# A change to a kernel

A Trainium2 kernel in raw Bass. Each change is traced through the code before it is run; then its result is given, and at the end why.

## The inputs

From the reference program:

~~~python
D_MODEL = 1024
BATCH = 1
SEQ = 256
DEPTH = 2
D_FF = 2816
NORM_EPS = 1e-6
LRU_WIDTH = 512
LRU_HEADS = 8
LRU_HEAD_DIM = LRU_WIDTH // LRU_HEADS
LRU_CONV_WIDTH = 4
LRU_C = 8.0
MLA_HEADS = 8
QK_NOPE_DIM = 64
QK_ROPE_DIM = 32
V_HEAD_DIM = 64
Q_LORA_RANK = 384
KV_LORA_RANK = 256
ROPE_THETA = 10000.0
Q_BLOCK = 128
CONV_CH = 512
CONV_WIDTH = 31
N_BRANCH = 3
IN_A = 2 * LRU_WIDTH
IN_B = Q_LORA_RANK + KV_LORA_RANK + QK_ROPE_DIM
IN_C = 2 * CONV_CH
IN_G = N_BRANCH * D_MODEL
D_IN = IN_A + IN_B + IN_C + IN_G
MAX_POS_OFFSET = 4096
HEAD_DIM = 64
FOX_HEADS = 4
NSA_HEADS = 8
NSA_KV_GROUPS = 2
DIL_HEADS = 4
MIX_WIDTH = (FOX_HEADS + NSA_HEADS + DIL_HEADS) * HEAD_DIM
DIL_PATTERNS = ((128, 1), (512, 4), (2048, 16))
ROPE_THETA_2 = 500000.0
ROPE_DIM = HEAD_DIM // 4
CMP_BLOCK = 32
CMP_STRIDE = 16
CMP_HIDDEN = 4 * HEAD_DIM
SEL_BLOCK = 64
SEL_TOPK = 16
NSA_WINDOW = 512
CONV_WIDTH_2 = 3
RMS_EPS = 1e-6
NEG_INF = -1e30
FORCE_SCORE = 1e9
N_IN = sum(IN_SPLITS)
def setup_inputs(seed=0):
    out = dict(first_inputs(seed))
    for name, value in second_inputs(seed + 1).items():
        if name != "x":
            out[name + "_2"] = value
    return out
def setup_inputs(seed=0):
    import zlib
    import numpy as np
    out = dict(_drawn_inputs(seed))
    spreads = {}
    factors = {'ffn1_norm': 3.328,
     'lru_b_gate': 32.303,
     'q_norm': 8.0,
     'kv_norm': 5.043,
     'conv_ln_g': 2.842,
     'ffn2_norm': 3.959,
     'b_nsa_gate_2': 8.0,
     'cmp_pos_k_2': 4.987,
     'conv_b_2': 4.937,
     'conv_ln_b': 5.925,
     'conv_b_out': 3.657}
    for name, (base, spread) in spreads.items():
        noise = np.random.default_rng([zlib.crc32(name.encode()), seed]).standard_normal(out[name].shape)
        drawn = base * np.exp(spread * noise) if base else spread * noise
        out[name] = __import__('jax').numpy.asarray(drawn.astype(out[name].dtype))
    for name, factor in factors.items():
        out[name] = (out[name] * factor).astype(out[name].dtype)
    return out
~~~

## The kernel

This version passes the check below. Parts that the changes do not touch are left out, as marked.

~~~python
import concourse.bass as bass
from concourse import mybir
from contextlib import ExitStack
import numpy as np
F32 = mybir.dt.float32
F32R = mybir.dt.float32r
I32 = mybir.dt.int32
ACT = mybir.ActivationFunctionType
ALU = mybir.AluOpType
AX = mybir.AxisListType
T = 256
P = 128
D = 1024
KT = D // P
DEPTH = 2
FF = 2816
FT = FF // P
HALF = FT // 2
BLOCK = P * P
RAW_SLOTS = 2
SPLIT_SLOTS = 4
AHEAD = 3
# ... lines 23 to 26 left out
RAW_UNITS1 = 2
# ... lines 28 to 31 left out
FFN_UNITS = [16] * FT + [HALF] * (2 * KT)
UNIT_ORDER1 = ([("pa", i) for i in range(4)]
# ... lines 34 to 37 left out
               + [("O", i) for i in range(5)])
# ... lines 39 to 44 stand in the diff
QKV_HEADS, NOPE, ROPE, VD = 8, 64, 32, 64
MLA_SCALE = (NOPE + ROPE) ** -0.5
CONV_TAPS, LRU_TAPS = 31, 4
def columns(fields):
    at, out = 0, {}
# ... lines 50 to 59 left out
def first_steps():
# ... lines 61 to 73 left out
    for u in range(8):
        s.append(("B", u))
        if u == MU_AFTER:
# ... lines 77 to 89 stand in the diff
    def __init__(self, steps, freer=FREER, fixed=FIXED_BANK):
        self.mark, self.bank, self.freer = {}, {}, {}
        marks = 0
        self.freed_until, main, last, self.before = {"a": 0, "v": 0}, 0, {}, {}
        for kind, i in steps:
# ... lines 95 to 126 left out
        self.marks, self.last = marks, last
class Signal:
    def __init__(self, sem, per, ahead=0):
        self.sem, self.per, self.ahead = sem, per, ahead
# ... lines 131 to 138 left out
    last = {("lr", 0): ("li", 1), ("uq", 0): ("uq", 1), ("uq", 2): ("uq", 3), ("uk", 0): ("uv", 1)}
# ... lines 140 to 154 left out
KC, VC, NQ, KS, KW, FQ, FK, DQ, DK, FGATE = 0, 1, 2, 6, 7, 8, 10, 12, 14, 16
# ... lines 156 to 165 left out
MIX2_BESIDE = {0: [("R", 0), ("f", 8)], 1: [("win", 0), ("va", 0)], 2: [("win", 1), ("va", 1)], 3: [("win", 2), ("f", 4)], 4: [("win", 3)],
               5: [("win", 4), ("f", 5)], 7: [("ca", 0), ("cmp", 0)], 8: [("ca", 1), ("cmp", 1)], 9: [("ct", 0)],
# ... lines 168 to 174 stand in the diff
    values = lambda n: ("W" if n in LAST_OF_TILE else "V", n)
# ... lines 176 to 188 left out
WIN = 2 * 512 + 96
# ... lines 190 to 192 left out
UNITS2 = [8 if u == ("f", 8) else UNIT_BLOCKS2[u[0]] for u in UNIT_ORDER2] + FFN_UNITS
# ... lines 194 to 205 left out
CONST2, NCONST2 = columns([("perm", P), ("dil", 384), ("pick", FOX_HEADS * P), ("cmp_bias", 2 * SLOT), ("cmp_keep", 2 * SLOT),
# ... lines 207 to 212 stand in the diff
    with ExitStack() as ctx:
        def sbuf(name, shape, dt=F32, stack=ctx):
            return stack.enter_context(nc.sbuf_tensor(name, shape, dt))
        raw = sbuf("raw", [P, RAW_SLOTS, 16 * P])
        w_hi = sbuf("w_hi", [P, SPLIT_SLOTS, 16 * P], F32R)
        w_lo = sbuf("w_lo", [P, SPLIT_SLOTS, 16 * P], F32R)
        x = sbuf("x", [P, KT, T])
        h_hi = sbuf("h_hi", [P, KT, T], F32R)
        h_lo = sbuf("h_lo", [P, KT, T], F32R)
        const = sbuf("const", [P, NCONST])
        vec = sbuf("vec", [P, NVEC])
        scr = sbuf("scr", [P, KT, T])
        sq = sbuf("sq", [P, 2, T])
        acc = sbuf("acc", [P, T])
        std = sbuf("std", [P, T])
        rinv = sbuf("rinv", [P, T + 2])
# ... lines 229 to 242 left out
        with ExitStack() as phase:
# ... lines 244 to 250 left out
            conv = sbuf("conv", [P, 4, T], F32, phase)
            derived = sbuf("derived", [P, 64], F32, phase)
            probs1 = sbuf("probs1", [P, 2, 384], F32, phase)
            probs_t1 = sbuf("probs_t1", [P, 2, 384], F32, phase)
# ... lines 255 to 277 stand in the diff
        key_pe = q1[:, 5]
# ... lines 279 to 309 left out
        banks = [ctx.enter_context(nc.psum_tensor(f"bank{b}", [P, 512], F32)) for b in range(8)]
        def col(name, n=0, at=VEC1, rows=slice(0, P)):
            return vec[rows, at[name] + n:at[name] + n + 1]
        def signal(name, per=0, ahead=0):
            return Signal(ctx.enter_context(nc.semaphore(name)), per, ahead)
# ... lines 315 to 326 left out
            def out(self, group):
                return banks[self.g.bank[group]] if group in self.g.bank else None
            def done(self, layer, group, more=0):
                return self.done_sem(layer, self.g.mark[group] + more)
            def bank_free(self, layer, group):
                before = self.g.before[group]
                wrapped = before is None
                before = before or self.g.last[self.g.bank[group]]
                who, n = self.g.freer[before]
                s = self.freed[who]
                return s(layer, n - s.per) if wrapped else s(layer, n)
# ... lines 338 to 349 left out
            def freed_sem(self, group):
                return self.freed[self.g.freer[group][0]].sem
            def taken(self, layer, group, more=0):
                who, n = self.g.freer[group]
                return self.freed[who](layer, n + more)
        work1 = Work("1", layer_steps1())
# ... lines 356 to 373 left out
        n1 = Norms("1", 3, 3)
# ... lines 375 to 382 left out
        rate_ready = signal("rate_ready", 1)
# ... lines 384 to 412 stand in the diff
        m_hi_ready = signal("m_hi_ready", KT)
        m_split = signal("m_split", KT)
        max_ready = signal("max_ready", QKV_HEADS)
# ... lines 416 to 422 stand in the diff
        n2 = Norms("2", 4, 2)
# ... lines 424 to 454 left out
        hid2_made = signal("hid2_made", FT)
# ... lines 456 to 461 stand in the diff
                sp.wait_ge(stream.lo_ready.sem, more + (s - RAW_SLOTS + 1))
            sp.dma_start(raw[:, s % RAW_SLOTS, 0:n], src).then_inc(stream.raw_full[s % RAW_SLOTS].sem, 16)
        def split_hi(act, s, more=0, half=0):
            n, before = stream.units[s] * P, s - SPLIT_SLOTS
            act.wait_ge(stream.raw_full[s % RAW_SLOTS].sem, half * 16 + 16 * (s // RAW_SLOTS + 1))
# ... lines 467 to 473 stand in the diff
                act.wait_ge(stream.raw_full[s % RAW_SLOTS].sem, 16 * (s // RAW_SLOTS + 1))
                act.wait_ge(*work.done_sem(l, mark))
            at = slice(half * half_n, (half + 1) * half_n)
            act.activation(w_hi[:, s % SPLIT_SLOTS, at], raw[:, s % RAW_SLOTS, at],
                           ACT.Copy).then_inc(stream.hi_ready.sem if half else half_hi_ready.sem, 1)
        def split_lo_part(dve, l, s, half):
            half_n = stream.units[s] * P // 2
            at = slice(half * half_n, (half + 1) * half_n)
            if half:
                dve.wait_ge(stream.hi_ready.sem, s + 1)
            else:
                dve.wait_ge(*half_hi_ready(l, 2))
            last = dve.tensor_tensor(w_lo[:, s % SPLIT_SLOTS, at], raw[:, s % RAW_SLOTS, at],
                                     w_hi[:, s % SPLIT_SLOTS, at].bitcast(F32), ALU.subtract)
# ... lines 488 to 495 stand in the diff
            pe.wait_ge(stream.lo_ready.sem, more + (s + 1))
# ... lines 497 to 499 left out
            def until(self, s):
                while self.next <= min(s, self.units - 1):
                    self.one(self.next)
                    self.next += 1
        def product(pe, out, s, block, x_hi, x_lo, start, stop, skip=False):
            hi = w_hi[:, s % SPLIT_SLOTS, block * P:block * P + P]
            lo = w_lo[:, s % SPLIT_SLOTS, block * P:block * P + P]
            pe.matmul(out, hi, x_hi, start=start, stop=False, skip_group_check=skip)
            pe.matmul(out, hi, x_lo, start=False, stop=False, skip_group_check=skip)
            return pe.matmul(out, lo, x_hi, start=False, stop=stop, skip_group_check=skip)
# ... lines 510 to 528 left out
        def by_tiles(pe, work, l, groups, tile_ready, tile_used=None, stat_after=None, stat=None):
            outs = [(work.out(g)[:, half * T:half * T + T], s, half) for g, s in groups for half in range(2)]
            for k in range(KT):
# ... lines 532 to 540 left out
                if tile_used is not None and k < KT - 1:
# ... lines 542 to 547 stand in the diff
            pe.matmul(out, x_hi, hi, start=start, stop=False)
            pe.matmul(out, x_lo, hi, start=False, stop=False)
            return pe.matmul(out, x_hi, lo, start=False, stop=stop)
        def norm_pe(pe, work, nm, l, n, tokens=False):
            pe.wait_ge(*nm.sq_summed(l, KT * n + KT))
            pe.wait_ge(*work.bank_free(l, ("stat", n)))
# ... lines 554 to 570 left out
        def norm_act_root(act, work, nm, l, n, into, width=T, loaded=False):
# ... lines 572 to 577 left out
        def gain1(l, n, t):
            return const[:, bass.ds(t + (CONST["gain1"] + KT * (3 * l + n)), 1)]
# ... lines 580 to 591 left out
        def true_high(act, nm, l, gain, work, last_raw, beside=None):
            for t in range(KT):
                if t == KT // 2 and beside is not None:
                    beside()
                act.wait_ge(*nm.x_scaled(l, t + 1))
                act.wait_ge(*(nm.raw_used(l, t + 1) if t < KT - 1 else work.done(l, last_raw)))
                act.activation(h_hi[:, t], scr[:, t], ACT.Identity, scale=gain(t)).then_inc(nm.true_hi_ready.sem, 1)
# ... lines 599 to 784 left out
        def load_loop(sp, src, at, count, skip=0):
# ... lines 786 to 813 left out
        def softmax_act_exp(act, probs, row, parity, ready, signal_):
# ... lines 815 to 817 left out
            act.activation(probs[:, parity, P:384], probs[:, parity, P:384], ACT.Exp,
                           bias=row[:, 8 * parity + 1:8 * parity + 2],
# ... lines 820 to 830 left out
        def softmax_act_norm(act, probs, row, parity, ready, signal_):
            act.wait_ge(*ready)
            act.activation(probs[:, parity, 0:P], probs[:, parity, 0:P], ACT.Identity,
                           scale=row[:, 8 * parity + 4:8 * parity + 5])
            act.activation(probs[:, parity, P:384], probs[:, parity, P:384], ACT.Identity,
                           scale=row[:, 8 * parity + 5:8 * parity + 6]).then_inc(signal_.sem, 1)
        UNIT_OF = {u: n for n, u in enumerate(UNIT_ORDER1)}
        for u, same in ((("lr", 1), ("lr", 0)), (("li", 0), ("lr", 0)), (("li", 1), ("lr", 0)), (("uq", 1), ("uq", 0)),
                        (("uq", 3), ("uq", 2)), (("uk", 1), ("uk", 0)), (("uv", 0), ("uk", 0)), (("uv", 1), ("uk", 0))):
            UNIT_OF[u] = UNIT_OF[same]
# ... lines 841 to 846 stand in the diff
            weights_ready(pe, at1 + 1)
            by_tiles(pe, work, l, [(("pa", i), at1 + i) for i in range(2)], lambda k: n1.h_ready(l, KT + k + 1), n1.raw_used,
                     3, lambda: norm_pe(pe, work, n1, l, 1))
            weights_ready(pe, at1 + 2)
            by_tiles(pe, work, l, [(("pa", 2), at1 + 2)], lambda k: n1.true_ready(l, k + 1))
            for kind, i in STEPS1[3:]:
# ... lines 853 to 882 left out
                if kind == "V":
                    pe.wait_ge(*work.taken(l, ("T", 2 * i + 1)))
                    pe.wait_ge(*work.bank_free(l, g))
                    if i == 0:
                        pe.wait_ge(*work.taken(l, ("uv", 1)))
                    for e in range(2):
                        h = 2 * i + e
                        last = values_pe(pe, out[64 * e:64 * e + 64, 0:T],
# ... lines 891 to 933 stand in the diff
                    for half, k in order:
# ... lines 935 to 939 left out
        def lam_root_act(act, l):
            act.wait_ge(*lam_ready(l, 1))
            act.activation(derived[:, 28:32], derived[:, 24:28], ACT.Exp, scale=-1.0).then_inc(lam_exp.sem, 1)
        def mixer1_act(act, l, split):
            work, at1 = work1, LAYER1_AT[l] + MIX1_AT
            for kind, i in EVAC1:
# ... lines 946 to 958 stand in the diff
                        t, src = 2 * i + half, out[:, half * T:half * T + T]
# ... lines 960 to 964 left out
                    last.then_inc(work.freed_sem(g), 1)
                    if i == 1:
                        act.preload_act_table_set(SIGMOID)
                    if i == 2:
                        act.wait_ge(*ratio_ready(l, 1))
                        act.activation(r_g[:], r_g[:], ACT.Exp, scale=0.5).then_inc(root_ready.sem, 1)
                elif kind == "stat_lat":
                    split.until(at1 + UNIT_OF["pc", 0] + AHEAD)
                    act.wait_ge(*work.done(l, g))
                    act.activation(lat_acc[:, 0:T], out[:, 0:T], ACT.Ln, scale=1.0 / 384, bias=eps_col)
# ... lines 975 to 986 stand in the diff
                elif kind == "pa":
                    if i < RAW_UNITS1:
                        act.wait_ge(*work.taken(l, g))
                        act.activation(pad_r[:, i, LRU_TAPS - 1:], pad_r[:, i, LRU_TAPS - 1:], ACT.Identity, bias=col("b_pa", i))
                        act.activation(gelu[:, i], gelu[:, i], ACT.Gelu_apprx_tanh, bias=col("b_pa", 4 + i)).then_inc(pa_ready.sem, 1)
                    else:
                        act.wait_ge(*work.done(l, g))
                        act.activation(pad_r[:, i, LRU_TAPS - 1:], out[:, 0:T], ACT.Identity, bias=col("b_pa", i))
                        act.activation(gelu[:, i], out[:, T:2 * T], ACT.Gelu_apprx_tanh,
                                       bias=col("b_pa", 4 + i)).then_inc(work.freed_sem(g), 1)
# ... lines 997 to 1013 left out
                elif kind in ("lr", "li"):
                    act.wait_ge(*work.done(l, g))
                    into, bias = (r_g, "lru_br") if kind == "lr" else (i_g, "lru_bi")
# ... lines 1017 to 1020 left out
                    if g == ("li", 1):
# ... lines 1022 to 1030 left out
                        act.activation(ratio, r_g[:], ACT.Ln, scale=-2.0, bias=tiny_col)
# ... lines 1032 to 1037 stand in the diff
                    act.wait_ge(*work.done(l, g))
# ... lines 1039 to 1047 stand in the diff
                    if n >= 2:
                        act.wait_ge(*merge_step(l, n - 1))
                    last = act.activation(gate[:, i % 2], out[:, 0:T], ACT.Tanh, scale=0.5,
                                          bias=derived[:, BRANCH_VEC[kind] + i:BRANCH_VEC[kind] + i + 1])
                    if kind == "C":
                        act.activation(y_b[:, i % 2], out[:, T:2 * T], ACT.Identity,
# ... lines 1054 to 1062 stand in the diff
                    act.activation(std[:], out[:, 0:T], ACT.Ln, scale=1.0 / 512, bias=eps_col)
                    act.drain().then_inc(work.freed_sem(g), 1)
                    act.activation(std[:], std[:], ACT.Exp, scale=-0.5).then_inc(ln_std.sem, 1)
# ... lines 1066 to 1074 stand in the diff
                elif kind == "O":
# ... lines 1076 to 1106 left out
            yield
# ... lines 1108 to 1114 stand in the diff
                for pair, j in ((pair, j) for pair in range(2) for j in range(CONV_TAPS)):
# ... lines 1116 to 1128 left out
            def low_merged(i):
                dve.wait_ge(*m_hi_ready(l, i + 1))
                dve.tensor_tensor(m_lo[:, i], merged[:, i], m_hi[:, i].bitcast(F32), ALU.subtract).then_inc(m_split.sem, 1)
            def convolve(n):
                for _ in range(n):
                    next(tap, None)
# ... lines 1135 to 1141 stand in the diff
                        lam = vec[:, VEC1["lam"]:VEC1["lam"] + 4]
                        dve.tensor_scalar(derived[:, 36:40], lam, -1.0, None, ALU.mult)
# ... lines 1144 to 1150 stand in the diff
                        dve.drain()
                        dve.tensor_tensor(derived[:, 40:44], derived[:, 40:44], derived[:, 36:40], ALU.add)
# ... lines 1153 to 1161 stand in the diff
                    for j in range(LRU_TAPS):
                        w = col("lru_w", LRU_TAPS * i + j)
                        if j == 0:
                            dve.tensor_scalar(xa[:, i], pad_r[:, i, 0:T], w, col("lru_b", i), ALU.mult, ALU.add)
                        else:
                            dve.drain()
# ... lines 1168 to 1176 stand in the diff
                    dve.tensor_tensor(i_g[:], i_g[:], xa[:], ALU.mult)
# ... lines 1178 to 1184 stand in the diff
                    dve.drain()
                    dve.tensor_tensor(xa[:], xa[:], gelu[:], ALU.mult).then_inc(ya_made.sem, 1)
                elif kind == "stat_lat":
                    split.until(at1 + UNIT_OF["pc", 0] + AHEAD)
                    dve.wait_ge(*lat_std(l, 1))
                    for t in range(5):
                        gain = col("q_norm", t) if t < 3 else col("kv_norm", t - 3)
# ... lines 1192 to 1201 stand in the diff
                                             ALU.add, ALU.mult).then_inc(work.freed_sem(g), 1)
# ... lines 1203 to 1225 left out
                elif kind == "S":
# ... lines 1227 to 1237 stand in the diff
                        dve.wait_ge(*gate_ready(l, i + 1))
# ... lines 1239 to 1245 stand in the diff
                            low_merged(i - 1)
                        dve.wait_ge(*work.taken(l, g))
                        dve.scalar_tensor_tensor(sq[:, i % 2], gate[:, i % 2], 1.0, y_b[:, i % 2], ALU.add, ALU.mult)
                    else:
                        dve.wait_ge(*gate_ready(l, KT + i + 1))
                        dve.scalar_tensor_tensor(sq[:, i % 2], gate[:, i % 2], 1.0, out[:, T:2 * T], ALU.add,
                                                 ALU.mult).then_inc(work.freed_sem(g), 1)
                    dve.drain()
                    dve.tensor_tensor(merged[:, i], merged[:, i], sq[:, i % 2], ALU.add).then_inc(merge_step.sem, 1)
# ... lines 1255 to 1265 stand in the diff
                    dve.drain()
                    dve.tensor_tensor(conv[:], conv[:], std[:].unsqueeze(1).to_broadcast([P, 4, T]),
                                      ALU.subtract).then_inc(centred.sem, 1)
# ... lines 1269 to 1644 left out
            dve.drain().then_inc(work2.freed_sem(("O", i)), 1)
# ... lines 1646 to 1781 left out
        def packed(w, units, at, l, count=1):
# ... lines 1783 to 1785 left out
        block = ctx.enter_context(nc.Block())
# ... lines 1787 to 1837 left out
        def _(act):
# ... lines 1839 to 1847 left out
            for l in range(DEPTH):
                at = LAYER1_AT[l]
                split.until(at + FFN_AHEAD - 1)
                norm_act_root(act, work1, n1, l, 0, rinv)
# ... lines 1852 to 1858 stand in the diff
                split.until(at + FFN1_AT + FFN_AHEAD - 1)
# ... lines 1860 to 1956 left out
        for half in range(2):
# ... lines 1958 to 1965 left out
    pa, pb, pc, pg = np.split(w, [1024, 1696, 2720], axis=1)
    key = np.concatenate([np.zeros((D, 64), w.dtype), pe_swapped(pb[:, 640:672])], axis=1)
    lat = np.concatenate([pb[:, 0:640], key], axis=1)
    uq = i["w_uq"][l].reshape(384, QKV_HEADS, NOPE + ROPE)
    uq = np.concatenate([uq[..., :NOPE], pe_swapped(uq[..., NOPE:])], axis=-1)
    ukv = i["w_ukv"][l].reshape(256, QKV_HEADS, NOPE + VD)
    uk = np.ascontiguousarray(ukv[..., :NOPE]).reshape(256, -1)
    uv = np.ascontiguousarray(ukv[..., NOPE:]).reshape(256, -1)
# ... lines 1974 to 1982 left out
    for kind, n in UNIT_ORDER1:
# ... lines 1984 to 1995 left out
        elif kind in branches:
# ... lines 1997 to 2011 left out
    by = dict(b_pb=cols(np.concatenate([b[1024:1664], kpe])), b_pc=cols(b[1696:2720]), b_pa=cols(b[0:1024]),
              b_gate=cols(b[2720:]), lru_b=cols(i["lru_conv_b"][l]),
              lru_w=i["lru_conv_w"][l].T.reshape(4, P, LRU_TAPS).transpose(1, 0, 2).reshape(P, -1),
              lru_br=cols(np.ascontiguousarray(gb[:, 0:64]).ravel()), lru_bi=cols(np.ascontiguousarray(gb[:, 64:128]).ravel()),
              lam=cols(i["lru_lambda"][l]), q_norm=cols(i["q_norm"][l]), kv_norm=cols(i["kv_norm"][l]),
              dw_w=i["conv_dw_w"][l].T.reshape(4, P, CONV_TAPS).transpose(1, 0, 2).reshape(P, -1),
# ... lines 2018 to 2027 left out
    freq, phase = np.zeros((P, 1)), np.zeros((P, 1))
# ... lines 2029 to 2057 left out
    for kind, n in UNIT_ORDER2:
        if kind == "f":
            out.append(tiles_of(tiles, F_TILES[n]))
        elif kind in ("va", "vb"):
            out.append(unit(tile_blocks((va if kind == "va" else vb)[512 * n:512 * n + 512])))
        elif kind in ("ca", "cmp"):
# ... lines 2064 to 2071 left out
    by = dict(norm1=cols(i["attn_post_norm_2"][l]),
              norm3=cols(i["ffn_post_norm_2"][l]),
              b_forget=np.concatenate([i["b_forget_2"][l], np.zeros(P - FOX_HEADS, np.float32)])[:, None],
              b_nsa=np.tile(i["b_nsa_gate_2"][l][None], (P, 1)), pos_k=pos(i["cmp_pos_k_2"][l]), pos_v=pos(i["cmp_pos_v_2"][l]),
              w2k=tile_blocks(i["cmp_w2_k_2"][l]), w2v=tile_blocks(i["cmp_w2_v_2"][l]),
              conv_w=np.concatenate([cols(i["conv_w_2"][l, tap]) for tap in range(3)], axis=1), conv_b=cols(i["conv_b_2"][l]))
# ... lines 2078 to 2125 left out
~~~

## The check

Each version is built for the chip and then run in the instruction-level simulator with its race detector on. The run must end, and the outputs must be finite and agree with the reference within bounds. A version can fail by a data race, a semaphore race, a deadlock, NaN or inf, wrong values, a read of memory that it has not written, or a refusal by the build. The simulator fills memory that was never written with NaN and refuses most reads of bytes that still belong to an earlier tile.

## Change 1, to the kernel above

~~~diff
--- before.py
+++ after.py
@@ -39,6 +39,7 @@
 UNIT_BLOCKS1 = dict(pa=16, pb=16, lr=8, pc=16, uq=12, uk=16, A=12, B=12, C=12, O=16)
 MIX1_UNITS = [8 if u in (("O", 3), ("O", 4)) else UNIT_BLOCKS1[u[0]] for u in UNIT_ORDER1]
 UNITS1 = FFN_UNITS + MIX1_UNITS + FFN_UNITS
+PARTED1 = [dict(lr=0, uq=0, uk=0, A=8, B=8, C=8).get(u[0], n) for u, n in zip(UNIT_ORDER1, MIX1_UNITS)]
 MIX1_AT = len(FFN_UNITS)
 FFN1_AT = MIX1_AT + len(MIX1_UNITS)
 assert len(UNITS1) % SPLIT_SLOTS == 0
@@ -77,13 +78,18 @@
             s.append(("stat_mu", 0))
         if u == LN_AFTER:
             s.append(("stat_ln", 0))
-    return s + [("C", t) for t in range(8)] + [("O", i) for i in range(5)]
-MU_AFTER, LN_AFTER = 4, 6
+    for t in range(8 + GATES_AHEAD):
+        if t < 8:
+            s.append(("Cg", t))
+        if t >= GATES_AHEAD:
+            s.append(("C", t - GATES_AHEAD))
+    return s + [("O", i) for i in range(5)]
+MU_AFTER, LN_AFTER, GATES_AHEAD = 6, 7, 2
 STEPS1 = first_steps()
-EVAC1 = list(STEPS1)
+EVAC1 = [g for g in STEPS1 if g[0] != "Cg"]
 EVAC1.remove(("stat_lat", 0))
 EVAC1.insert(EVAC1.index(("pc", 0)), ("stat_lat", 0))
-FREER = dict(pb="a", pc="v", pa="a", stat_lat="a", uq="v", uk="a", uv="a", lr="a", li="a", S="v", T="a", V="v",
+FREER = dict(pb="a", pc="v", pa="a", stat_lat="a", uq="v", uk="a", uv="a", lr="a", li="a", S="v", T="a", V="a",
              A="v", C="a", B="v", O="v", stat_mu="v", stat_ln="a", stat="a", up="v", down="v") | {("pa", 0): "v", ("pa", 1): "v"}
 FIXED_BANK = dict(stat_lat=7, stat_mu=7, stat_ln=7, stat=7, T=6, V=7)
 class Groups:
@@ -168,7 +174,7 @@
                10: [("f", 6), ("c2", 0)], 11: [("cum", 0)], 12: [("SC", 0), ("f", 7)], 13: [("cum", 1), ("R", 6)],
                14: [("R", 7), ("TC", 0)], 16: [("J", 0)], 17: [("K", 0)], 18: [("K", 1)], 20: [("J", 1)], 21: [("K", 2)], 23: [("K", 3)],
                25: [("K", 4)], 27: [("K", 5)]}
-NOT_ON_PE = ("win",)
+NOT_ON_PE = ("win", "Cg")
 PROBS2 = 4
 def second_steps():
     s = list(MIX2_FIRST)
@@ -207,6 +213,7 @@
                            ("own", NSA_HEADS)])
 NVEC = max(NVEC1, NVEC2)
 ALL_UNITS = UNITS1 * DEPTH + UNITS2 * DEPTH
+PARTED = (FFN_UNITS + PARTED1 + FFN_UNITS) * DEPTH + UNITS2 * DEPTH
 LAYER1_AT = [l * len(UNITS1) for l in range(DEPTH)]
 LAYER2_AT = [DEPTH * len(UNITS1) + l * len(UNITS2) for l in range(DEPTH)]
 def build(nc, io):
@@ -255,23 +262,17 @@
             row1 = sbuf("row1", [P, 16], F32, phase)
             with ExitStack() as early:
                 lat = sbuf("lat", [P, 5, T], F32, early)
-                lat_hi = sbuf("lat_hi", [P, 5, T], F32R, early)
-                lat_lo = sbuf("lat_lo", [P, 5, T], F32R, early)
-            cv_hi = sbuf("cv_hi", [P, 4, T], F32R, phase)
-            cv_lo = sbuf("cv_lo", [P, 4, T], F32R, phase)
-            o1_hi = sbuf("o1_hi", [P, 4, T], F32R, phase)
-            o1_lo = sbuf("o1_lo", [P, 4, T], F32R, phase)
+                w_lat = sbuf("w_lat", [P, 22 * P], F32, early)
+            o1 = sbuf("o1", [P, 4, T], F32, phase)
+            sbuf("rest", [P, 3, 4, T], F32, phase)
             pad_r = sbuf("pad_r", [P, 4, T + LRU_TAPS - 1], F32, phase)
             gelu = sbuf("gelu", [P, 4, T], F32, phase)
             xa = sbuf("xa", [P, 4, T], F32, phase)
             a_t = sbuf("a_t", [P, 4, T], F32, phase)
             i_g = sbuf("i_g", [P, 4, T], F32, phase)
+            w_whole = sbuf("w_whole", [P, SPLIT_SLOTS * 4 * P], F32, phase)
             with ExitStack() as early:
-                xa_hi = sbuf("xa_hi", [P, 4, T], F32R, early)
-                xa_lo = sbuf("xa_lo", [P, 4, T], F32R, early)
                 r_g = sbuf("r_g", [P, 4, T], F32, early)
-            ya_hi = sbuf("ya_hi", [P, 4, T], F32R, phase)
-            ya_lo = sbuf("ya_lo", [P, 4, T], F32R, phase)
             gate = sbuf("gate", [P, 2, T], F32, phase)
             y_b = sbuf("y_b", [P, 2, T], F32, phase)
         rope_t = a_t[:].rearrange("p (e f) t -> p e (f t)", e=2)
@@ -384,29 +385,23 @@
         pa_ready = signal("pa_ready", RAW_UNITS1)
         lat_std = signal("lat_std", 1)
         lat_normed = signal("lat_normed", 1)
-        lat_hi_ready = signal("lat_hi_ready", 1)
-        lat_split = signal("lat_split", 1)
         key_turned = signal("key_turned", 1)
         key_rope_ready = signal("key_rope_ready", 1)
         q_nope_ready = signal("q_nope_ready", 4)
         q_ready = signal("q_ready", 4)
         sig_ready = signal("sig_ready", 4)
         xa_ready = signal("xa_ready", 1)
-        xa_hi_ready = signal("xa_hi_ready", 1)
-        xa_split = signal("xa_split", 1)
         decay_ready = signal("decay_ready", 1)
         ratio_ready = signal("ratio_ready", 1)
         root_ready = signal("root_ready", 1)
+        root_used = signal("root_used", 1)
         ya_made = signal("ya_made", 1)
-        ya_hi_ready = signal("ya_hi_ready", 1)
-        ya_split = signal("ya_split", 1)
         conv_ready = signal("conv_ready", 1)
         centred = signal("centred", 1)
         centred_sq = signal("centred_sq", 1)
         ln_std = signal("ln_std", 1)
         ln_made = signal("ln_made", 1)
-        cv_hi_ready = signal("cv_hi_ready", 1)
-        cv_split = signal("cv_split", 1)
+        cv_made = signal("cv_made", 1)
         gate_ready = signal("gate_ready", 16)
         merge_step = signal("merge_step", 24)
         x_mixed = signal("x_mixed", KT)
@@ -416,7 +411,6 @@
         exp_ready = signal("exp_ready", QKV_HEADS)
         sums_ready = signal("sums_ready", QKV_HEADS)
         probs_ready = signal("probs_ready", QKV_HEADS)
-        o_hi_ready = signal("o_hi_ready", 4)
         work2 = Work("2", layer_steps2(), FREER2, FIXED_BANK2)
         stream = Stream(ALL_UNITS, [(work1, l, mark) for l in range(DEPTH) for mark in used_marks1(work1.g.mark)]
                         + [(work2, l, mark) for l in range(DEPTH) for mark in used_marks2(work2.g.mark)])
@@ -456,6 +450,20 @@
         silu2_ready = signal("silu2_ready", FT)
         hid2_hi_ready = signal("hid2_hi_ready", FT)
         hid2_ready = signal("hid2_ready", FT)
+        LAT_BLOCKS = 10
+        def unit_kind(s):
+            return UNIT_ORDER1[s % len(UNITS1) - MIX1_AT]
+        def whole_part(s, block, blocks):
+            unit = unit_kind(s)
+            if unit == ("uk", 0):
+                return scr[:].rearrange("p k t -> p (k t)")[:, block * P:(block + blocks) * P]
+            if unit == ("uq", 2) and block >= LAT_BLOCKS:
+                return sq[:, 0, (block - LAT_BLOCKS) * P:(block - LAT_BLOCKS + blocks) * P]
+            if unit[0] == "uq":
+                at = block + (12 if unit[1] else 0)
+                return w_lat[:, at * P:(at + blocks) * P]
+            at = (4 * (s % SPLIT_SLOTS) if PARTED[s] else 0) + block
+            return w_whole[:, at * P:(at + blocks) * P]
         def load_unit(sp, s, src, more=0):
             n = stream.units[s] * P
             if s >= RAW_SLOTS:
@@ -467,7 +475,16 @@
             if before >= 0:
                 work, l, mark = stream.used[before]
                 act.wait_ge(*work.done_sem(l, more + mark))
-            act.activation(w_hi[:, s % SPLIT_SLOTS, 0:n], raw[:, s % RAW_SLOTS, 0:n], ACT.Copy).then_inc(stream.hi_ready.sem, 1)
+            parted = PARTED[s] * P
+            if parted:
+                last = act.activation(w_hi[:, s % SPLIT_SLOTS, 0:parted], raw[:, s % RAW_SLOTS, 0:parted], ACT.Copy)
+            if parted < n:
+                count = (n - parted) // P
+                cut = LAT_BLOCKS if unit_kind(s) == ("uq", 2) else count
+                last = act.activation(whole_part(s, 0, cut), raw[:, s % RAW_SLOTS, parted:parted + cut * P], ACT.Copy)
+                if cut < count:
+                    last = act.activation(whole_part(s, cut, count - cut), raw[:, s % RAW_SLOTS, parted + cut * P:n], ACT.Copy)
+            last.then_inc(stream.hi_ready.sem, 1)
         def split_hi_part(act, s, half):
             n, half_n, (work, l, mark) = stream.units[s] * P, stream.units[s] * P // 2, stream.used[s - SPLIT_SLOTS]
             if half == 0:
@@ -488,8 +505,11 @@
             if half:
                 last.then_inc(stream.lo_ready.sem, 1)
         def split_lo(dve, s, more=0):
-            n = stream.units[s] * P
+            n = PARTED[s] * P
             dve.wait_ge(stream.hi_ready.sem, more + (s + 1))
+            if n == 0:
+                dve.sem_inc(stream.lo_ready.sem, 1)
+                return
             dve.tensor_tensor(w_lo[:, s % SPLIT_SLOTS, 0:n], raw[:, s % RAW_SLOTS, 0:n],
                               w_hi[:, s % SPLIT_SLOTS, 0:n].bitcast(F32), ALU.subtract).then_inc(stream.lo_ready.sem, 1)
         def weights_ready(pe, s, more=0):
@@ -542,6 +562,8 @@
                     last.then_inc(tile_used.sem, 1)
                 if k == stat_after:
                     stat()
+        def whole_product(pe, out, s, block, y, start, stop):
+            return pe.matmul(out, whole_part(s, block, 1), y, start=start, stop=stop)
         def tokens_product(pe, out, s, at, width, x_hi, x_lo, start, stop):
             hi = w_hi[:, s % SPLIT_SLOTS, at:at + width]
             lo = w_lo[:, s % SPLIT_SLOTS, at:at + width]
@@ -841,6 +863,7 @@
         BRANCH_VEC = dict(A=0, C=16, B=8)
         O_TILES = [(0, 1), (2, 3), (4, 5), (6,), (7,)]
         LAST_OUTPUTS = ("O", 3), ("O", 4)
+        LAST_GATES = ("C", 6), ("C", 7)
         def mixer1_pe(pe, l):
             work, at1 = work1, LAYER1_AT[l] + MIX1_AT
             work.wait_banks_free(pe, l, [("pa", i) for i in range(3)])
@@ -891,43 +914,45 @@
                                          [v1[:, m, h * VD:(h + 1) * VD] for m in range(2)], probs_t1, e)
                     last.then_inc(work.done_sem.sem, 1)
                     continue
-                weights_ready(pe, s)
-                pe.wait_ge(*work.bank_free(l, g))
+                if kind == "Cg":
+                    weights_ready(pe, at1 + UNIT_OF["C", i])
+                    pe.wait_ge(*work.bank_free(l, ("C", i)))
+                    for k in range(KT):
+                        product(pe, work.out(("C", i))[:, 0:T], at1 + UNIT_OF["C", i], k, h_hi[:, k], h_lo[:, k], k == 0, k == KT - 1)
+                    continue
+                if kind != "C":
+                    weights_ready(pe, s)
+                    pe.wait_ge(*work.bank_free(l, g))
                 if kind in ("pb", "pc", "pa"):
                     for half in range(2):
                         for k in range(KT):
                             last = product(pe, out[:, half * T:half * T + T], s, half * KT + k, h_hi[:, k], h_lo[:, k],
                                            k == 0, k == KT - 1)
                 elif kind == "uq":
-                    pe.wait_ge(*lat_split(l, 1))
+                    pe.wait_ge(*lat_normed(l, 1))
                     for half in range(2):
                         for k in range(3):
-                            last = product(pe, out[:, half * T:half * T + T], s, 6 * (i % 2) + 3 * half + k, lat_hi[:, k],
-                                           lat_lo[:, k], k == 0, k == 2)
+                            last = whole_product(pe, out[:, half * T:half * T + T], s, 6 * (i % 2) + 3 * half + k, lat[:, k], k == 0, k == 2)
                 elif kind == "uk":
                     for half in range(2):
                         for k in range(2):
-                            last = product(pe, out[:, half * T:half * T + T], s, 4 * i + 2 * half + k, lat_hi[:, 3 + k],
-                                           lat_lo[:, 3 + k], k == 0, k == 1)
+                            last = whole_product(pe, out[:, half * T:half * T + T], s, 4 * i + 2 * half + k, lat[:, 3 + k], k == 0, k == 1)
                 elif kind == "uv":
                     for k in range(2):
-                        last = tokens_product(pe, out[:, 0:512], s, 8 * P + 512 * k, 512, lat_hi[:, 3 + k, i * P:(i + 1) * P],
-                                              lat_lo[:, 3 + k, i * P:(i + 1) * P], k == 0, k == 1)
+                        last = pe.matmul(out[:, 0:512], lat[:, 3 + k, i * P:(i + 1) * P], whole_part(s, 8 + 4 * k, 4), start=k == 0, stop=k == 1)
                 elif kind in ("lr", "li"):
-                    pe.wait_ge(*xa_split(l, 1))
+                    pe.wait_ge(*xa_ready(l, 1))
                     for half in range(2):
                         t = 2 * i + half
-                        last = product(pe, out[:, half * T:half * T + T], s, (4 if kind == "li" else 0) + t, xa_hi[:, t],
-                                       xa_lo[:, t], True, True)
+                        last = whole_product(pe, out[:, half * T:half * T + T], s, (4 if kind == "li" else 0) + t, xa[:, t], True, True)
                 elif kind in ("A", "C", "B"):
-                    for k in range(KT):
+                    for k in range(KT if kind != "C" else 0):
                         product(pe, out[:, 0:T], s, k, h_hi[:, k], h_lo[:, k], k == 0, k == KT - 1)
-                    y_hi, y_lo = dict(A=(ya_hi, ya_lo), B=(o1_hi, o1_lo), C=(cv_hi, cv_lo))[kind]
                     if i == 0:
-                        pe.wait_ge(*(ya_split(l, 1) if kind == "A" else cv_split(l, 1) if kind == "C"
-                                     else work.taken(l, ("V", 3))))
+                        pe.wait_ge(*(ya_made(l, 1) if kind == "A" else cv_made(l, 1) if kind == "C" else work.taken(l, ("V", 3))))
                     for k in range(4):
-                        last = product(pe, out[:, T:2 * T], s, KT + k, y_hi[:, k], y_lo[:, k], k == 0, k == 3)
+                        y = dict(A=xa, B=o1, C=conv)[kind][:, k]
+                        last = whole_product(pe, out[:, T:2 * T], s, k, y, k == 0, k == 3)
                 elif kind == "O":
                     halves_, late = range(len(O_TILES[i])), KT - 1 if i == 0 else KT
                     order = [(half, k) for half in halves_ for k in range(late)] + [(half, k) for half in halves_ for k in range(late, KT)]
@@ -946,13 +971,10 @@
                 g = (kind, i)
                 out = work.out(g)
                 late = kind in ("lr", "li", "A", "B")
-                if g in UNIT_OF and not late and g not in LAST_OUTPUTS:
+                if g in UNIT_OF and not late and g not in LAST_OUTPUTS and g not in LAST_GATES:
                     split.until(at1 + UNIT_OF[g] + AHEAD)
                 if g == ("pa", 0):
                     lam_root_act(act, l)
-                if g == ("pb", 0):
-                    act.wait_ge(*xa_ready(l, 1))
-                    act.activation(xa_hi[:], xa[:], ACT.Copy).then_inc(xa_hi_ready.sem, 1)
                 if kind == "pb":
                     act.wait_ge(*work.done(l, g))
                     for half in range(2):
@@ -975,12 +997,10 @@
                     act.activation(lat_acc[:, T:2 * T], out[:, T:2 * T], ACT.Ln, scale=1.0 / 256, bias=eps_col)
                     act.drain().then_inc(work.freed_sem(g), 1)
                     act.activation(lat_acc, lat_acc, ACT.Exp, scale=-0.5).then_inc(lat_std.sem, 1)
-                    act.wait_ge(*lat_normed(l, 1))
-                    act.activation(lat_hi[:], lat[:], ACT.Copy).then_inc(lat_hi_ready.sem, 1)
-                    act.wait_ge(*ya_made(l, 1))
-                    act.activation(ya_hi[:], xa[:], ACT.Copy).then_inc(ya_hi_ready.sem, 1)
                 elif kind == "pc":
                     act.wait_ge(*work.done(l, g))
+                    if i == 0:
+                        act.wait_ge(*root_used(l, 1))
                     if i >= 2:
                         act.wait_ge(*work.taken(l, ("pc", i - 2)))
                     act.activation(gate[:, i % 2], out[:, T:2 * T], ACT.Sigmoid, bias=col("b_pc", 4 + i)).then_inc(sig_ready.sem, 1)
@@ -1032,6 +1052,8 @@
                         act.drain()
                         act.activation(r_g[:], r_g[:], ACT.Ln, scale=-1.0, bias=ones[:, 0:1]).then_inc(decay_ready.sem, 1)
                 elif kind == "S":
+                    if i >= 2:
+                        split.until(at1 + UNIT_OF["A", i - 2] + AHEAD)
                     softmax_act_exp(act, probs1, row1, i % 2, max_ready(l, i + 1), exp_ready)
                     softmax_act_norm(act, probs1, row1, i % 2, sums_ready(l, i + 1), probs_ready)
                 elif kind == "T":
@@ -1039,9 +1061,11 @@
                     if i >= 2:
                         act.wait_ge(*work.done(l, ("V", i // 2 - 1)))
                     act.activation(probs_t1[:, i % 2, :], out[:, 0:384], ACT.Copy).then_inc(work.freed_sem(g), 1)
+                    if i + 2 >= QKV_HEADS:
+                        split.until(at1 + UNIT_OF["A", i] + AHEAD)
                 elif kind == "V":
                     act.wait_ge(*work.done(l, g))
-                    act.activation(o1_hi[:, i], out[:, 0:T], ACT.Copy).then_inc(o_hi_ready.sem, 1)
+                    act.activation(o1[:, i], out[:, 0:T], ACT.Copy).then_inc(work.freed_sem(g), 1)
                 elif kind in ("A", "B", "C"):
                     n = "ABC".index(kind) * KT + i
                     act.wait_ge(*work.done(l, g))
@@ -1054,9 +1078,12 @@
                                        bias=col("b_pw", i)).then_inc(work.freed_sem(g), 1)
                         act.wait_ge(*merge_step(l, n + 1))
                         act.activation(m_hi[:, i], merged[:, i], ACT.Copy).then_inc(m_hi_ready.sem, 1)
+                        if g in LAST_GATES:
+                            split.until(at1 + UNIT_OF[g] + AHEAD)
                     else:
                         last.then_inc(gate_ready.sem, 1)
-                        split.until(at1 + UNIT_OF[g] + AHEAD)
+                        if kind == "B":
+                            split.until(at1 + UNIT_OF[g] + AHEAD)
                 elif kind == "stat_ln":
                     act.preload_act_table_set(LOG_EXP)
                     act.wait_ge(*work.done(l, g))
@@ -1066,9 +1093,8 @@
                     act.preload_act_table_set(SILU)
                     act.wait_ge(*ln_made(l, 1))
                     for t in range(4):
-                        act.activation(conv[:, t], conv[:, t], ACT.Silu, scale=col("ln_g", t), bias=col("ln_b", t))
-                    act.drain()
-                    act.activation(cv_hi[:], conv[:], ACT.Copy).then_inc(cv_hi_ready.sem, 1)
+                        last = act.activation(conv[:, t], conv[:, t], ACT.Silu, scale=col("ln_g", t), bias=col("ln_b", t))
+                    last.then_inc(cv_made.sem, 1)
                 elif kind == "stat_mu":
                     act.wait_ge(*centred(l, 1))
                     act.activation(i_g[:], conv[:], ACT.Square).then_inc(centred_sq.sem, 1)
@@ -1108,7 +1134,7 @@
         def log1p_series(dve, e, out, s, s2):
             for _ in log1p_steps(dve, e, out, s, s2):
                 pass
-        TAPS_AT = dict(pc=4, uq=1, uk=2, uv=2, S=2, A=7, B=12)
+        TAPS_AT = dict(pc=4, uq=0, uk=0, uv=0, S=2, A=7, B=12)
         def mixer1_dve(dve, l, split):
             work, at1 = work1, LAYER1_AT[l] + MIX1_AT
             def taps():
@@ -1135,7 +1161,7 @@
             for kind, i in EVAC1:
                 g = (kind, i)
                 out = work.out(g)
-                if g in UNIT_OF and kind not in ("A", "B") and g not in LAST_OUTPUTS:
+                if g in UNIT_OF and kind not in ("A", "B", "C") and g not in LAST_OUTPUTS:
                     split.until(at1 + UNIT_OF[g] + AHEAD)
                 if kind == "pa":
                     if i == 0:
@@ -1144,7 +1170,13 @@
                         dve.drain()
                         dve.tensor_tensor(derived[:, 24:28], derived[:, 36:40], lam, ALU.max).then_inc(lam_ready.sem, 1)
                         dve.tensor_scalar(derived[:, 0:24], vec[:, VEC1["b_gate"]:VEC1["b_gate"] + 24], 0.5, None, ALU.mult)
-                    if i == 1:
+                    if i == 0:
+                        split.until(at1 + UNIT_OF["pb", 1])
+                        for t in range(RAW_UNITS1):
+                            raw_out = work.out(("pa", t))
+                            dve.wait_ge(*work.done(l, ("pa", t)))
+                            dve.tensor_tensor(pad_r[:, t, LRU_TAPS - 1:], raw_out[:, 0:T], rinv[:, 0:T], ALU.mult)
+                            dve.tensor_tensor(gelu[:, t], raw_out[:, T:2 * T], rinv[:, 0:T], ALU.mult).then_inc(work.freed_sem(("pa", t)), 1)
                         dve.wait_ge(*lam_exp(l, 1))
                         log1p_series(dve, derived[:, 28:32], derived[:, 40:44], derived[:, 44:48], derived[:, 48:52])
                         dve.tensor_scalar(derived[:, 36:40], derived[:, 36:40], 0.0, None, ALU.max)
@@ -1153,9 +1185,6 @@
                         dve.drain()
                         dve.tensor_scalar(derived[:, 32:36], derived[:, 40:44], -8.0, None, ALU.mult).then_inc(rate_ready.sem, 1)
                     if i < RAW_UNITS1:
-                        dve.wait_ge(*work.done(l, g))
-                        dve.tensor_tensor(pad_r[:, i, LRU_TAPS - 1:], out[:, 0:T], rinv[:, 0:T], ALU.mult)
-                        dve.tensor_tensor(gelu[:, i], out[:, T:2 * T], rinv[:, 0:T], ALU.mult).then_inc(work.freed_sem(g), 1)
                         dve.wait_ge(*pa_ready(l, i + 1))
                     else:
                         dve.wait_ge(*work.taken(l, g))
@@ -1168,9 +1197,6 @@
                             last = dve.scalar_tensor_tensor(xa[:, i], pad_r[:, i, j:j + T], w, xa[:, i], ALU.mult, ALU.add)
                     if i == 3:
                         last.then_inc(xa_ready.sem, 1)
-                elif kind == "pb" and i == 0:
-                    dve.wait_ge(*xa_hi_ready(l, 1))
-                    dve.tensor_tensor(xa_lo[:], xa[:], xa_hi[:].bitcast(F32), ALU.subtract).then_inc(xa_split.sem, 1)
                 elif g == ("li", 1):
                     dve.wait_ge(*decay_ready(l, 1))
                     dve.tensor_tensor(r_g[:], ratio, r_g[:], ALU.subtract).then_inc(ratio_ready.sem, 1)
@@ -1178,7 +1204,7 @@
                 elif kind == "pb" and i == 2:
                     dve.drain()
                     dve.wait_ge(*root_ready(l, 1))
-                    dve.tensor_tensor(i_g[:], i_g[:], r_g[:], ALU.mult)
+                    dve.tensor_tensor(i_g[:], i_g[:], r_g[:], ALU.mult).then_inc(root_used.sem, 1)
                     dve.drain()
                     for t in range(4):
                         dve.tensor_tensor_scan(xa[:, t], a_t[:, t], i_g[:, t], 0.0, ALU.mult, ALU.add)
@@ -1192,10 +1218,6 @@
                         r = lat_acc[:, 0:T] if t < 3 else lat_acc[:, T:2 * T]
                         last = dve.scalar_tensor_tensor(lat[:, t], lat[:, t], gain, r, ALU.mult, ALU.mult)
                     last.then_inc(lat_normed.sem, 1)
-                    dve.wait_ge(*lat_hi_ready(l, 1))
-                    dve.tensor_tensor(lat_lo[:], lat[:], lat_hi[:].bitcast(F32), ALU.subtract).then_inc(lat_split.sem, 1)
-                    dve.wait_ge(*ya_hi_ready(l, 1))
-                    dve.tensor_tensor(ya_lo[:], xa[:], ya_hi[:].bitcast(F32), ALU.subtract).then_inc(ya_split.sem, 1)
                 elif kind == "pc":
                     dve.wait_ge(*sig_ready(l, i + 1))
                     dve.scalar_tensor_tensor(glu[:, i, CONV_TAPS - 1:], out[:, 0:T], col("b_pc", i), gate[:, i % 2],
@@ -1227,11 +1249,10 @@
                     if i >= 2:
                         dve.wait_ge(*work.done(l, ("T", i - 2)))
                     softmax_dve_max(dve, work, l, g, MLA_SCALE, causal, probs1, row1, i % 2, max_ready)
+                    if i >= 2:
+                        split.until(at1 + UNIT_OF["A", i - 2] + AHEAD)
                     convolve(TAPS_AT[kind])
                     softmax_dve_sums(dve, row1, i % 2, exp_ready(l, i + 1), sums_ready)
-                elif kind == "V":
-                    dve.wait_ge(*o_hi_ready(l, i + 1))
-                    dve.tensor_tensor(o1_lo[:, i], out[:, 0:T], o1_hi[:, i].bitcast(F32), ALU.subtract).then_inc(work.freed_sem(g), 1)
                 elif kind in ("A", "B", "C"):
                     if kind == "A":
                         convolve(TAPS_AT[kind])
@@ -1239,7 +1260,8 @@
                         dve.scalar_tensor_tensor(merged[:, i], gate[:, i % 2], 1.0, out[:, T:2 * T], ALU.add,
                                                  ALU.mult).then_inc(work.freed_sem(g), 1)
                         dve.drain().then_inc(merge_step.sem, 1)
-                        split.until(at1 + UNIT_OF[g] + AHEAD)
+                        if i + 2 >= QKV_HEADS:
+                            split.until(at1 + UNIT_OF[g] + AHEAD)
                         continue
                     if kind == "C":
                         if i:
@@ -1255,11 +1277,10 @@
                     if kind == "B":
                         split.until(at1 + UNIT_OF[g] + AHEAD)
                         convolve(TAPS_AT[kind] if i < MU_AFTER - 1 else 4 * CONV_TAPS)
-                        if i == KT - 1:
-                            dve.wait_ge(*cv_hi_ready(l, 1))
-                            dve.tensor_tensor(cv_lo[:], conv[:], cv_hi[:].bitcast(F32), ALU.subtract).then_inc(cv_split.sem, 1)
                     if g == ("C", KT - 1):
                         low_merged(KT - 1)
+                    if kind == "C":
+                        split.until(at1 + UNIT_OF[g] + AHEAD)
                 elif kind == "stat_mu":
                     dve.wait_ge(*work.done(l, g))
                     dve.tensor_scalar(std[:], out[:, 0:T], 1.0 / 512, None, ALU.mult).then_inc(work.freed_sem(g), 1)
@@ -1852,7 +1873,9 @@
                 act.preload_act_table_set(SILU)
                 ffn_act(act, l, 0, at, (l, 1), split)
                 norm_act_root(act, work1, n1, l, 1, rinv)
-                true_high(act, n1, l, lambda t: gain1(l, 1, t), work1, ("pa", RAW_UNITS1 - 1))
+                true_high(act, n1, l, lambda t: gain1(l, 1, t), work1, ("pa", RAW_UNITS1 - 1),
+                          lambda: split.until(at + MIX1_AT + UNIT_OF["pb", 0]))
+                split.until(at + MIX1_AT + UNIT_OF["pb", 1])
                 act.wait_ge(*vec_full(l, 16))
                 mixer1_act(act, l, split)
                 act.drain().then_inc(vec_free.sem, 1)
~~~

### Trace

1. Hunks in order.
- `PARTED1`/`PARTED` give the blocks per unit still split high/low: 0 for lr, uq, uk; 8 for A, B, C.
- `first_steps` issues ("Cg", t) two steps before ("C", t). `MU_AFTER` and `LN_AFTER` become 6 and 7. V is freed by "a". `NOT_ON_PE` gains "Cg".
- SBUF: the lat, cv, o1, xa and ya pairs go; `w_lat`, `o1`, `rest`, `w_whole` come.
- Signals: the split signals go; `root_used` and `cv_made` come.
- `whole_part`, `split_hi`, `split_lo` and `whole_product` handle whole float32 weights.
- PE reads `lat`, `xa`, `o1`, `conv` directly.
- ACT and DVE move `split.until` calls for A and C; the evacuation of pa 0 and 1 is gathered at i == 0; `true_high` gets a `beside`.

2. Space. The first overlay was max(5120 + 2·5120, 4·4096) = 16384 bytes. Now `lat` 5120 + `w_lat` 11264 = 16384 against `o1` 4096 + `rest` 12288 = 16384. The second was max(3·4096, 2·4096 + 2·2048) = 12288; now it is `w_whole` 8192 plus max(4096, 2048 + 2048) = 12288. There is no growth.

3. Does `whole_part` stay in bounds? uk has 16 blocks, 2048 columns, which is all of `scr`. uq 0 takes `w_lat` blocks 0 to 11. uq 2 takes 12 to 21, and its blocks 10 and 11 go to `sq[:, 0]`, 256 columns. lr takes `w_whole` 0 to 7. A, B and C take 4·(s%4) to 4·(s%4)+3, at most 15. The PE index for uq is at most 6 + 3 + 2 = 11, on both sides of the cut. Indices close.

4. Are the operands legal? `whole_product` pairs float32 weights with float32 moving data into PSUM. The uv form has a 128-column stationary slice and 512 moving columns, one bank. All bytes come from ACT or DVE results in SBUF. Legal.

5. `o1` lies on `lat[:, 0:4]`. ACT writes `o1` after `work.done(l, g)` for V 0, and PE issues V 0 only after `pe.wait_ge(*work.taken(l, ("uv", 1)))`, past the last read of `lat`. Closed by that wait.

6. `gate` and `y_b` now lie on `r_g`. ACT first writes `gate` at pc 0. The last DVE read of `r_g` is the multiply that increments `root_used`, and ACT has `act.wait_ge(*root_used(l, 1))` at i == 0. DVE reaches it through `root_ready`, which ACT issues at pb 2, before pc 0 in the old order that waited `ya_made` in stat_lat. No cycle, no overlap.

7. `xa` is read directly by lr and li, then overwritten by the scan. DVE waits `decay_ready`, which ACT raises in ("li", 1) after `work.done(l, g)`. PE's reads are therefore over. A reads `xa` after `ya_made`. `conv` for C follows `cv_made`, attached to the last of four FIFO activations. Both hold.

8. C order on PE: Cg0, Cg1, Cg2, C0, Cg3, C1, ... Cg7, C5, C6, C7. Cg2 needs the low part of unit C2: DVE does it at the end of B7, +3. Cg3 needs C3: hi at the top of ACT C0 (waits for B7), low at the end of DVE C0, which waits only for C0. Middle: Cg6 needs hi at ACT C3, whose slot waits for C2; C2 follows Cg4. Last: O0 is split at ACT C5, O1 and O2 after C6 and C7. No cycle appears. Each gate half is closed before the other half starts in its bank, and `first_mm` clears bits, not data.

9. A's splits: S2 asks for A3 (waits uv 1), S3 for A4 (waits A0), S7 for B0, T6 for B1 (waits A5), T7 for B2 (waits A6). DVE does S2 to S7, then A6 and A7. The interleaving lines are left out; the surviving `("T", i - 2)` wait suits it.

10. pa and `beside`: at t = 4 ACT splits up to pb 0, whose slot waits for pa 0 on PE, which needs only raw tiles. Its raw load needs an earlier low part; the FFN lead is left out. The batched DVE reads of pa 0 and 1 wait `done` of each. No printed line makes a cycle.

11. The new branch in `split_lo`: with n == 0 it runs `dve.wait_ge(stream.hi_ready.sem, more + (s + 1))` and then `dve.sem_inc(stream.lo_ready.sem, 1)`. Does that increment stay behind the previous unit's? Unit s-1 ends with `tensor_tensor(...).then_inc(stream.lo_ready.sem, 1)`, which fires on completion. The Trainium skill's PSUM page says that semaphore operations are sequencer instructions and that the sequencer waits for earlier ones only to be dispatched; a standalone signal belongs on a drain. No drain stands here, while elsewhere the kernel writes `dve.drain().then_inc(...)`.

12. Does the `hi_ready` wait order them? hi(s) on ACT needs raw s, whose load waits for `lo_ready` ≥ s - 1, the low part of s-2. It also waits for PE's use of s-4. Neither implies that the low part of s-1 is done. So with s = uq 0, DVE can have the subtraction of s-1 in flight. By the skill's timings a 2048-element float32 subtract takes about 2.3 µs on DVE.

13. Consequence: `lo_ready` goes from s-1 to s by the bare increment. PE's `pe.wait_ge(stream.lo_ready.sem, more + (s + 1))` for unit s-1, which needs s, passes while `w_lo` of s-1 is being written. The load of s+1 waits for the same count and overwrites `raw[:, (s-1) % 2]`, still being read. One wait can thus be met by two increments. For uq 0, uq 2, uk in a row the bare increments follow each other; likely only the first of a run matters.

14. Weighing. Layout, overlays, the C lead and the split moves close on printed lines. The open place is the undrained `sem_inc` on `lo_ready`, which different increments can satisfy in either order. The neighbouring unit order is left out, but some split unit precedes each whole run. If the detector treats DVE program order as completion order, the version passes; by the stated rule it does not. The forecast is a semaphore race, with the data race on `w_lo` and `raw` behind it.

Verdict before the run: it fails with a semaphore race (chance of passing: 47 in 100).

### Result

The version failed with a semaphore race.

~~~text
SemaphoreRace: DVE (I-14197) increments semaphore 163:lo_ready from 50 to 51 and is not ordered after SP (I-144)'s wait for it >= 50, which can be met by DVE (I-14187) (incremented it to 50) and also by this update: on hardware the wait may pass after either.
~~~

## Trying a fix

Steps 11 to 13 found it. Bare `dve.sem_inc(stream.lo_ready.sem, 1)` is DVE I-14197, 50 to 51, so s = 50, likely uq 0. I-14187 completes unit 49; SP I-144 waits for 50 before loading unit 51 into the same raw slot. The signal needs a drain.

~~~diff
--- before.py
+++ after.py
@@ -509,5 +509,5 @@
             dve.wait_ge(stream.hi_ready.sem, more + (s + 1))
             if n == 0:
-                dve.sem_inc(stream.lo_ready.sem, 1)
+                dve.drain().then_inc(stream.lo_ready.sem, 1)
                 return
             dve.tensor_tensor(w_lo[:, s % SPLIT_SLOTS, 0:n], raw[:, s % RAW_SLOTS, 0:n],
~~~

The drain completes after all earlier DVE work, so 51 follows the increment to 50 that SP's wait counted. The one line serves lr, both uq units and uk in both layers. The count stays one per unit and no wait is added across engines, so no new cycle arises. The remaining risk is a fault the first one hid: the C lead, uk's weights in `scr`, or uq 2's in `sq`. Their printed orders hold. Chance of passing: 79 in 100.

The patched version passed the check.

The pass confirms the drained signal on the simulator; the patched version was not run on a chip. It cures the fault and keeps the whole change. It gives up the overlap of that signal with any DVE work in flight. No other bare increment is printed. "Likely uq 0" rests on the left-out unit order. "Their printed orders hold" overclaims: other users of `scr` and `sq` stand partly in left-out lines.

## Why change 1 failed

The Trainium skill's PSUM page decides the case. Semaphore operations run on the sequencer, which waits for earlier instructions to be dispatched, not completed. By that page, a standalone signal for work that may still be in flight belongs on a drain.

Before the change each unit's increment in `split_lo` sat on its own `tensor_tensor`, so it fired on completion, in the order of the subtractions. By the same page a chip could be harmed: raw weights overwritten while being read, or PE reading an unfinished `w_lo` (not run).

The trace in hindsight. The forecast was right; steps 11 to 13 decided it, and step 13's "load of s+1 waits for the same count" is the wait that the message reports. No counted number proved false. Step 14 overclaims with "overlays ... close on printed lines": step 3 checked bounds only, and no step traced who else uses `scr` and `sq` while they hold weights, or lr's `w_whole` blocks against A's. Step 10's "slot waits for pa 0" and the unit positions in steps 8 and 9 rest on left-out lines, as does step 13's "only the first of a run matters". The patched version's pass shows that the checker found nothing else there, including in the C lead and the moved splits.

To carry over. When a change lets an instruction that signaled on completion be skipped, check that the standalone increment replacing it sits on a drain, or that waits on the same semaphore cannot be met before earlier work completes.
